# A change to a kernel

A Trainium2 kernel in Tile. Each change is traced through the code before it is run; then its result is given, and at the end why.

## The inputs

From the reference program:

~~~python
D_MODEL = 1024
BATCH = 1
SEQ = 256
DEPTH = 2
CHUNK = 64
GLA_HEADS = 4
GLA_DK = 64
GLA_DV = 128
GLA_RANK = 16
GLA_TAU = 16.0
RET_HEADS = 4
RET_DK = 128
RET_DV = 128
ROPE_BASE = 10000.0
D_FF = 2816
N_EXPERTS = 8
TOP_K = 2
D_FF_EXPERT = 1408
EPS = 1e-6
GLA_QK = GLA_HEADS * GLA_DK
GLA_V = GLA_HEADS * GLA_DV
RET_QK = RET_HEADS * RET_DK
RET_V = RET_HEADS * RET_DV
MIX_WIDTH = GLA_V + RET_V
IN_SPLITS = (GLA_QK, GLA_QK, GLA_V, GLA_V, GLA_RANK, RET_QK, RET_QK, RET_V, RET_V)
IN_WIDTH = sum(IN_SPLITS)
N_DENSE = (DEPTH + 1) // 2
N_MOE = DEPTH // 2
F32 = jnp.float32
GRID_W = 64
CTX_LEN = 256
N_MIXERS = 2
N_A = (DEPTH + 1) // 2
N_B = DEPTH // 2
N_MOD = 9
CONV_DIM = D_MODEL
CONV_W = 3
MLA_HEADS = 8
QK_NOPE = 128
QK_ROPE = 64
QK_HEAD = QK_NOPE + QK_ROPE
V_HEAD = 128
Q_LORA = 256
KV_LORA = 128
QK_SCALE = QK_HEAD ** -0.5
Q_BLOCK = 128
_drawn_inputs = setup_inputs
def setup_inputs(seed=0):
    out = dict(first_inputs(seed))
    for name, value in second_inputs(seed + 1).items():
        if name != "x":
            out[name + "_2"] = value
    return out
def setup_inputs(seed=0):
    import zlib
    import numpy as np
    out = dict(_drawn_inputs(seed))
    spreads = {}
    factors = {'norm_mix_g': 3.217,
     'norm_ffn_g': 2.972,
     'gla_b_alpha': 4.737,
     'gla_norm_g': 8.0,
     'ret_gn_g': 4.397,
     'ret_gn_b': 4.259,
     'ctx_2': 4.111,
     'mla_g_qa_2': 8.0,
     'mla_g_kva_2': 6.75,
     'mla_g_q_2': 8.0,
     'mla_g_k_2': 8.0}
    for name, (base, spread) in spreads.items():
        noise = np.random.default_rng([zlib.crc32(name.encode()), seed]).standard_normal(out[name].shape)
        drawn = base * np.exp(spread * noise) if base else spread * noise
        out[name] = __import__('jax').numpy.asarray(drawn.astype(out[name].dtype))
    for name, factor in factors.items():
        out[name] = (out[name] * factor).astype(out[name].dtype)
    return out
~~~

## The kernel

This version passes the check below. Parts that the changes do not touch are left out, as marked.

~~~python
from contextlib import ExitStack
import numpy as np
import concourse.bass as bass
import concourse.tile as tile
from concourse import mybir
from concourse._compat import with_exitstack
F32 = mybir.dt.float32
F32R = mybir.dt.float32r
I32 = mybir.dt.int32
AF = mybir.ActivationFunctionType
OP = mybir.AluOpType
AX = mybir.AxisListType
D = 1024
KD = 8
TOK = 256
# ... lines 16 to 25 left out
VECS = [("norm_mix_g", 16), ("norm_ffn_g", 16), ("final_g", 8), ("gla_norm_g", 8), ("ret_gn_g", 8), ("ret_gn_b", 8),
        ("g_norm_2", 48), ("sc_conv_2", 24), ("mla_g_qa_2", 2), ("mla_g_kva_2", 1), ("mla_g_q_2", 2), ("mla_g_k_2", 2),
        ("b_mod_2_0", 72), ("ada_b", 96), ("b_mod_2_1", 72), ("c", 8)]
NV = sum(n for _, n in VECS)
class Stream:
    def __init__(self, nc, raw, split, nraw, nsplit):
        self.nc, self.raw, self.split = nc, raw, split
        self.nraw, self.nsplit = nraw, nsplit
        self.units, self.steps, self.deferred, self.behind, self.lows = [], [], [], [], []
    def step(self, units, fn, late=False, after=0, keep=False):
        self.steps.append((len(self.units), len(units), fn, late, keep))
        self.units += units
# ... lines 38 to 46 stand in the diff
    def run(self):
        nc, U = self.nc, self.units
        order = [i for i, u in enumerate(U) if u[1]]
        rank = {u: r for r, u in enumerate(order)}
        raws, parts = {}, {}
        st = dict(load=0, prep=0, early=0, used=0)
        freed = [False] * len(U)
        seq, held = [], []
        for i, u in enumerate(U):
            if self.behind[i]:
                held.append([i, self.behind[i]])
                continue
            seq.append(i)
# ... lines 60 to 64 left out
        def loads():
            while st["load"] < len(U):
# ... lines 67 to 71 left out
                a, b = src.shape[1], src.shape[2]
                t = self.raw.tile([128, 2048], F32, name="raw")
                v = t[:, :a * b].rearrange("p (a b) -> p a b", a=a)
# ... lines 75 to 81 stand in the diff
                assert st["load"] > before
            v = raws.pop(i)
            a, b = v.shape[1], v.shape[2]
            layout = U[i][2] if len(U[i]) > 2 else None
            if layout is not None:
                b = layout[0]
            hi = self.split.tile([128, 2048], F32R, name="whi")
# ... lines 89 to 95 stand in the diff
                    self.lows.append(lambda ld=ld, sv=sv, hd=hd: nc.vector.tensor_sub(ld, sv, hd.bitcast(F32)))
                else:
                    nc.vector.tensor_sub(ld, sv, hd.bitcast(F32))
            parts[i] = (h, l)
            if split_later:
# ... lines 101 to 114 stand in the diff
            st["early"] = n
            st["used"] += n
# ... lines 117 to 123 stand in the diff
            loads()
            need = [i for i in range(a, a + n) if U[i][1]]
            if need:
                preps(rank[need[-1]] + 1)
                if not late:
                    preps(len(order))
            got = []
            for i in range(a, a + n):
                if U[i][1]:
                    got.append(parts.pop(i))
                else:
                    assert i in raws
                    got.append(raws.pop(i))
# ... lines 137 to 155 left out
class Weight:
    def __init__(self, a, ap, units):
        self.a, self.ap, self.units = a, ap, units
    def __getitem__(self, i):
        return Weight(self.a[i], self.ap, self.units)
    def unit(self, k0, k1, c0, c1):
# ... lines 162 to 164 left out
def kmajor(w, k0, k1, c0, c1):
    if isinstance(w, Weight):
        return w.unit(k0, k1, c0, c1)
    return w[k0 * 128:k1 * 128, c0:c1].rearrange("(k p) n -> p k n", p=128)
@with_exitstack
def body(ctx: ExitStack, tc: tile.TileContext, A: dict, out: bass.AP):
# ... lines 171 to 173 left out
    cst = ctx.enter_context(tc.tile_pool(name="cst", bufs=1))
    rawp = ctx.enter_context(tc.tile_pool(name="rawp", bufs=5))
    splp = ctx.enter_context(tc.tile_pool(name="splp", bufs=3))
    tmp = ctx.enter_context(tc.tile_pool(name="tmp", bufs=5))
    ctx.enter_context(tc.manual_schedule())
    S = Stream(nc, rawp, splp, 5, 3)
    mm = nc.tensor.matmul
    def bank():
        return ps_a.tile([128, 512], F32, name="acc")
    def tbank():
        return ps_t.tile([128, 512], F32, name="tb")
    def T():
        return tmp.tile([128, 512], F32, name="T")
    ident = cst.tile([128, 128], F32, name="ident")
    conds = [cst.tile([128, D], F32, name=f"cond{i}") for i in range(2)]
# ... lines 189 to 208 left out
    def vc(name, i, n=1):
        return VT[:, col[name] + i:col[name] + i + n]
    nc.scalar.activation(conds[0], conds[0], AF.Silu)
    def second_conds():
        for t, name in zip(conds, ("c_2", "c_ctx_2")):
            nc.gpsimd.dma_start(t, A[name].to_broadcast([128, D]))
            nc.scalar.activation(t, t, AF.Silu)
    MOD = {}
    queue = []
    def getmod(*key):
        return MOD[key]
    def column(w, cond, bias, out, last=True):
        nc.vector.tensor_tensor_reduce(w if last else T().bitcast(mybir.dt.bfloat16), w, cond, 1.0, bias, OP.mult,
                                       OP.add, out)
    def mod_steps(key, unit, bias, nvec):
        state = {}
        def mk(u):
            def fn(raw):
                if u == 0:
                    state["m"] = cst.tile([128, nvec, KD], F32, name="mod" + "_".join(map(str, key)))
                for j in range(2):
                    m = 2 * u + j
                    for i in range(nvec):
                        column(raw[:, j], conds[i], vc(bias[0], bias[1] + m), state["m"][:, i, m:m + 1],
                               i == nvec - 1)
                if u == 3:
                    MOD[key] = state["m"]
# ... lines 236 to 252 stand in the diff
            while queue[0][1] is None:
                S.step([], queue.pop(0)[2])
            key, src, fn = queue.pop(0)
            S.step([(src, False)], fn, after=2)
    def need(key):
        while any(q[0] == key for q in queue):
            fill(1)
    def warm(n):
# ... lines 261 to 269 stand in the diff
    def rate(r):
        pace["rate"], pace["due"] = r, 0.0
    def do(fn):
        S.step([], fn)
    H = [cst.tile([128, KD, TOK], F32, name=f"H{i}") for i in range(2)]
    def rsqrt_ops(ms, n):
        y = tmp.tile([128, 32], F32, name="rs", bufs=2)[:, :n]
# ... lines 277 to 305 left out
    class Stat:
        def __init__(self, off):
            self.off = off
            self.s = slice(off, off + TOK)
            self.H = H[off // TOK]
            self.pend = self.R = None
# ... lines 312 to 324 left out
        def mm(self):
            self.p = tbank()
            self.sums(self.p, 0, [accs[:, self.s], self.pend])
        def sums(self, p, b0, src):
            src = [x for x in src if x is not None]
            for j, t_ in enumerate(src):
                for t in range(2):
                    mm(p[:, blk(b0 + t)], t_[:, blk(t)], ones, start=(j == 0 and t == 0 and b0 == 0),
                       stop=(j == len(src) - 1), skip_group_check=True)
# ... lines 334 to 338 left out
        def rs(self):
            for op in self.rs_ops():
                op()
        def spread(self):
            self.R = tbank()
            bcast(self.R, [self.r[:, t:t + 1].to_broadcast([128, 128]) for t in range(2)])
# ... lines 345 to 364 left out
    class Final(Stat):
        def __init__(self):
            super().__init__(0)
            self.acc2 = cst.tile([128, TOK], F32, name="acc2")
            self.sq, self.n = [], 0
# ... lines 370 to 374 left out
        def take(self):
            if self.n == 0 and self.sq:
                self.p = tbank()
            for i, sq in enumerate(self.sq):
                for t in range(2):
                    mm(self.p[:, blk(i % 2 * 2 + t)], sq[:, blk(t)], ones, start=(self.n == 0), stop=True,
                       skip_group_check=True)
                    self.n += 1
            self.sq = []
        def mm(self):
            self.take()
        def rs(self):
            v = self.p.rearrange("p (t c) -> p t c", c=128)[:, :, 0]
            ms = tmp.tile([128, 32], F32, name="ms", bufs=2)
            nc.vector.tensor_scalar(ms[:, 0:2], v[:, 0:2], 1.0 / D, EPS, op0=OP.mult, op1=OP.add)
            nc.vector.tensor_scalar(ms[:, 2:4], v[:, 2:4], 1.0 / D, None, op0=OP.mult)
            nc.vector.scalar_tensor_tensor(ms[:, 2:4], ms[:, 0:2], EPS, ms[:, 2:4], op0=OP.mult, op1=OP.add)
            self.r = rsqrt(ms[:, 0:4], 4)
        def spread(self):
            self.R = tbank()
            bcast(self.R, [self.r[:, i:i + 1].to_broadcast([128, 128]) for i in (2, 3, 0, 1)])
            nc.scalar.copy(self.acc2, self.R[:, TOK:])
# ... lines 397 to 413 left out
        mm(o, whi, xhi, start=first, stop=False, skip_group_check=True)
        mm(o, whi, xlo, start=False, stop=False, skip_group_check=True)
        mm(o, wlo, xhi, start=False, stop=last, skip_group_check=True)
    def dot_x(o, xhi, xlo, whi, wlo, first, last):
        mm(o, xhi, whi, start=first, stop=False, skip_group_check=True)
        mm(o, xhi, wlo, start=False, stop=False, skip_group_check=True)
        mm(o, xlo, whi, start=False, stop=last, skip_group_check=True)
# ... lines 421 to 427 left out
    def out_proj(st, w, nk, T_, resid, k0=0, split=False, hook=None, between=None, kouter=False, late=False):
        kg = [(max(k, 0), k + 4) for k in range(-(-nk % 4), nk, 4)]
        holds = [{}, {}]
        order = [(cg, gi) for gi in range(len(kg)) for cg in range(2)] if kouter else \
            [(cg, gi) for cg in range(2) for gi in range(len(kg))]
        if True:
            for cg, gi in order:
# ... lines 435 to 471 left out
                act([kmajor(w, k0 + ka, k0 + kb, cg * 512, cg * 512 + 512)], fn,
                    late=late if cg == 1 and gi == len(kg) - 1 else False, quiet=kouter or cg == 1 and (split or gi == len(kg) - 1))
                if between is not None and cg == 0 and gi == 0:
                    do(between)
    def swiglu(st, T_, nff, w1, w3, w2, resid, entry, gp, hook=None):
# ... lines 477 to 494 left out
                    def fn(p1, p3, n=n):
                        st["g"] = gp()
                        nh_ = T_ // TOK
                        B = [[bank() for _ in range(2)] for _ in range(nh_)]
                        def mm_half(h, kcs):
                            for kc in kcs:
                                for i, (whi, wlo) in enumerate((p1, p3)):
                                    for j in range(n):
                                        dot_w(B[h][i][:, half(j)], whi[:, kc, blk(j)], wlo[:, kc, blk(j)],
                                              st["a"][0][:, kc, half(h)], st["a"][1][:, kc, half(h)],
                                              first=(kc == 0 and j == 0), last=(kc == KD - 1))
                        entry(mm_half, lambda h: evac(B[h][0], B[h][1], 0, n, h * TOK, TOK))
# ... lines 507 to 540 left out
    def entry_of(st, stats, ab, units=2):
# ... lines 542 to 605 left out
    def mixer(l, s_in, ab, resid):
        w = A["w_in"][l]
        st, m = {}, {}
        P = {}
# ... lines 610 to 643 left out
        units = [kmajor(w, 0, KD, 1536, 1664), kmajor(w, 0, KD, 0, 256)]
        if l == 0:
# ... lines 646 to 659 left out
                def fn(raw):
                    if k == 0:
                        xs["b"] = bank()
                    for j in range(4):
                        mm(xs["b"][32 * j:32 * j + 32, :], xs["c"][:, k, :], raw[:, 0, j * 512:(j + 1) * 512],
                           start=(k == 0), stop=(k == KD - 1), skip_group_check=True)
                    if then is not None:
                        then()
# ... lines 668 to 670 left out
            def go():
                row = T()
# ... lines 673 to 676 left out
                nc.vector.tensor_add(mod.rearrange("p (j q) -> p j q", j=4),
                                     p.rearrange("p (q j i) -> p i j q", q=4, j=4)[:, 0],
                                     vc("ada_b", 0, 2 * KD).rearrange("p (j q) -> p j q", j=4))
                nc.vector.scalar_tensor_tensor(A_, A_, 1.0, vc("norm_mix_g", 0, KD), op0=OP.add, op1=OP.mult)
                for k in range(KD + 1):
                    if k < KD:
                        t = xs["t", k] = T()[:, :TOK]
                        nc.vector.tensor_scalar(t, xs["v", k], A_[:, k:k + 1], mod[:, k:k + 1], op0=OP.mult, op1=OP.add)
                        nc.scalar.copy(st["a"][0][:, k], t)
# ... lines 686 to 688 left out
                S.free(2)
                S.ahead(2)
                first_out()
            do(condition)
            for k in range(KD):
                row_step(k, {0: first_stats, 2: normed}.get(k))
                if k == 4:
                    S.step([(u, True, None) for u in units], keep, late="none", keep=True)
            do(go)
        else:
            def first(pa, pq):
# ... lines 700 to 706 stand in the diff
                    for k in range(KD):
# ... lines 708 to 715 stand in the diff
                    whi, wlo = part
                    if u == 0:
                        hold[0], hold[1] = bank(), bank()
                    for b in range(2):
                        for k in range(4):
                            kc = 4 * u + k
                            dot_x(hold[b], st["a"][0][:, kc, blk(b)], st["a"][1][:, kc, blk(b)], whi[:, k], wlo[:, k],
                                  first=(kc == 0), last=(kc == KD - 1))
# ... lines 724 to 733 stand in the diff
                mm(z[:, b * 256:(b + 1) * 256], m["ga"][0:17, blk(b)], m["wal"][0:17, :],
                   start=(b == 0), stop=True, skip_group_check=True)
            e = T()
            nc.scalar.activation(e, z, AF.Abs)
            nc.scalar.activation(e, e, AF.Exp, scale=-1.0)
            nc.scalar.activation(e, e, AF.Ln, bias=1.0)
            m["la"] = P["p"].tile([128, 512], F32, name="la")
            nc.vector.scalar_tensor_tensor(m["la"], z, 0.0, e, op0=OP.min, op1=OP.subtract)
        def b_piece():
            b = bank()
            first = True
            for t in range(2):
                for p in range(2):
                    mm(b[:, p * 256 + t * 128:p * 256 + t * 128 + 128],
                       m["la"][:, t * 256 + p * 128:t * 256 + p * 128 + 128], m["K"][:, 0:128],
                       start=first, stop=True, skip_group_check=True)
                    first = False
            mt = lambda name: P["p"].tile([128, 512], F32, name=name)
            nc.sync.dma_start(m["dec"], A["consts"][:, C_DEC:C_DEC + 1536].rearrange("p (h c) -> p h c", h=4))
            bs = T()
            nc.scalar.copy(bs, b)
# ... lines 755 to 773 left out
        def score_piece():
            m["S"] = P["p"].tile([128, 1536], F32, name="S")[:, 0:1024].rearrange("p (h t) -> p h t", h=2)
# ... lines 776 to 855 left out
            def fn(b, o):
                x = o.rearrange("p (h c) -> p h c", h=4)
                x1, x2 = x[:, :, 0:64], x[:, :, 64:128]
                c = trig[:, 0, b][:, None, :].to_broadcast([128, 4, 64])
                s = trig[:, 1, b][:, None, :].to_broadcast([128, 4, 64])
                ta, tb = T(), T()
                va = ta.rearrange("p (u h c) -> p u h c", u=2, h=4)
                vb = tb.rearrange("p (u h c) -> p u h c", u=2, h=4)
                nc.vector.tensor_mul(va[:, 0], x1, c)
                nc.vector.tensor_mul(va[:, 1], x2, c)
                nc.vector.tensor_mul(vb[:, 0], x2, s)
                nc.vector.tensor_mul(vb[:, 1], x1, s)
                tag = f"rq{b}" if name == "rq" else "qk"[b]
                r = P["p"].tile([128, 512], F32, name=tag).rearrange("p (h u c) -> p h u c", h=4, u=2)
                nc.gpsimd.tensor_sub(r[:, :, 0], va[:, 0], vb[:, 0])
                nc.gpsimd.tensor_add(r[:, :, 1], va[:, 1], vb[:, 1])
                m[name, b] = r.rearrange("p h u c -> p h (u c)")
            return fn
        def rot_tr(name, scale):
            def fn():
                m[name] = P["p"].tile([128, 4, 256], F32, name=f"{name}T")
                for b in range(2):
                    t = tbank()
                    for h in range(4):
                        nc.tensor.transpose(t[:, blk(h)], m[name, b][:, h], ident)
                    nc.scalar.activation(m[name][:, :, blk(b)], t.rearrange("p (h t) -> p h t", h=4), AF.Copy, scale=scale)
            return fn
        def ret_scores():
            m["sd"] = P["p"].tile([128, 1536], F32, name="S").rearrange("p (h t) -> p h t", h=4)
            for h in range(4):
                bk = bank()
                mm(bk[:, 0:256], m["rk"][:, h, 0:128], m["rq"][:, h, :], start=True, stop=True, skip_group_check=True)
                mm(bk[:, 256:384], m["rk"][:, h, 128:256], m["rq"][:, h, 128:256], start=False, stop=True,
                   skip_group_check=True)
                nc.vector.tensor_mul(m["sd"][:, h], bk[:, :384], m["dec"][:, h])
        def ret_o():
            m["or"] = P["p"].tile([128, 2, 512], F32, name="or")
            for i in range(2):
                o = bank()
                for j in range(2):
                    h = 2 * i + j
                    mm(o[:, half(j)], m["rv", 0][:, blk(h)], m["sd"][:, h, 0:256], start=(j == 0), stop=False,
                       skip_group_check=True)
# ... lines 899 to 909 left out
        def r_norm2():
            for i in range(2):
                R = tbank()
                bcast(R, [m["rrs"][:, i * 4 + t:i * 4 + t + 1].to_broadcast([128, 128]) for t in range(4)])
                t = T()
                nc.vector.tensor_mul(t, m["or"][:, i], R)
                for j in range(2):
                    h = 2 * i + j
                    v = t[:, half(j)]
                    nc.scalar.activation(v, v, AF.Identity, scale=vc("ret_gn_g", 4 * l + h), bias=vc("ret_gn_b", 4 * l + h))
                    nc.vector.tensor_mul(v, v, gated("srg", h))
                    split_to(st["g"][0][:, 4 + h], st["g"][1][:, 4 + h], v)
        def silu_to(dst, i):
            def fn(o):
                m[dst, i] = P["p"].tile([128, 512], F32, name={"sg0": "sg0", "sg2": "qf", "srg0": "kb", "srg2": "rq0"}[f"{dst}{i}"])
                nc.scalar.activation(m[dst, i], o, AF.Silu)
            return fn
        def gated(dst, hd):
            return m[dst, hd // 2 * 2][:, half(hd % 2)]
        def rv_out(b, o):
# ... lines 930 to 942 stand in the diff
        do(rot_tr("rq", 128.0 ** -0.5))
# ... lines 944 to 957 stand in the diff
        do(close_pool)
    def moe(s_in, s_out, ab, resid):
        st, m = {}, {}
        P = {}
        W1, W3, W2 = A["moe_w1"][0], A["moe_w3"][0], A["moe_w2"][0]
        U1, U3, U2 = A["u_moe_w1"][0], A["u_moe_w3"][0], A["u_moe_w2"][0]
        def begin():
            p = P["p"] = open_pool("moe")
            m["hn"] = [p.tile([128, 2, D], F32R, name=f"hn{i}") for i in range(2)]
            m["ig"] = p.tile([128, 2, 136], F32, name="ig")
            m["K"] = const(p, C_LT, C_P)
            m["slot"] = p.tile([128, 2, NE], F32, name="slot")
            q = P["q"] = open_pool("moe_a")
# ... lines 971 to 990 stand in the diff
            for k in range(KD):
                dot_w(lg[:, 0:256], m["rp"][0][:, k], m["rp"][1][:, k], st["a"][0][:, k], st["a"][1][:, k],
                      first=(k == 0), last=(k == KD - 1))
            m["lt"] = T()[0:NE, 0:256]
            nc.scalar.copy(m["lt"], lg[0:NE, 0:256])
# ... lines 996 to 1001 stand in the diff
                for j in range(4):
                    nc.tensor.transpose(t[:, blk(j)], st["a"][i][:, 4 * g + j, blk(b)].bitcast(F32), ident)
                (nc.vector.tensor_copy if g and (i or b) else nc.scalar.copy)(m["hn"][i][:, b, g * 512:(g + 1) * 512], t)
        def choose():
            p = tbank()
            for b in range(2):
                nc.tensor.transpose(p[:, b * NE:(b + 1) * NE], m["lt"][:, blk(b)], ident[0:NE, 0:NE])
# ... lines 1009 to 1012 left out
            big = T()[:, 0:128].rearrange("p (b e f) -> p b e f", b=2, e=NE)
            eq = T()[:, 0:128].rearrange("p (b e f) -> p b e f", b=2, e=NE)
# ... lines 1015 to 1019 left out
            nc.vector.tensor_mul(eq, eq, ltm)
            nc.vector.tensor_add(big, big, eq)
# ... lines 1022 to 1027 stand in the diff
            sel = m["sel"]
            ls = m["K"][:, C_LS - C_LT:C_LS - C_LT + 128]
            parts = [[(ls, 0)], [(ones, 0), (ls, 1)], [(ones, 0), (ones, 1)]]
            for i, terms in enumerate(parts):
                for j, (a, b) in enumerate(terms):
                    mm(p[:, i * NE:(i + 1) * NE], a, sel[:, b], start=(i == 0), stop=(j == len(terms) - 1),
                       skip_group_check=True)
# ... lines 1035 to 1046 left out
            for b in range(2):
                nc.scalar.activation(e[:, b], L[:, b], AF.Exp, bias=sm[:, b:b + 1])
# ... lines 1049 to 1055 left out
        def rest():
            n = nc.values_load(m["mi"][0:1, 0:1], min_val=0, max_val=TOK)
            with tc.If(n > 128):
                with tc.tile_pool(name="rest", bufs=1) as r:
                    over = r.tile([128, 2, NE], F32, name="over")
                    nc.vector.scalar_tensor_tensor(over, m["slot"], 127.5, m["ig"][:, :, 128:136], op0=OP.is_gt, op1=OP.mult)
                    for e in range(NE):
# ... lines 1063 to 1067 left out
                        for f in range(11):
                            parts = []
                            for i, src in enumerate((kmajor(W1[e], 0, KD, f * 128, f * 128 + 128),
                                                     kmajor(W3[e], 0, KD, f * 128, f * 128 + 128),
                                                     W2[e][f * 128:(f + 1) * 128, :].rearrange("p (k n) -> p k n", n=128))):
                                raw = r.tile([128, KD, 128], F32, name="raw")
                                nc.gpsimd.dma_start(raw, src)
                                hi = r.tile([128, KD, 128], F32R, name=f"hi{i}")
                                lo = r.tile([128, KD, 128], F32R, name=f"lo{i}")
                                split_to(hi, lo, raw)
                                parts.append((hi, lo))
                            hb = tbank()
# ... lines 1080 to 1084 left out
                            nc.scalar.activation(s, hb[:, half(0)], AF.Silu)
# ... lines 1086 to 1088 left out
                            split_to(gh, gl, s)
                            for c in range(KD):
                                dot_w(ob[c // 2][:, half(c % 2)], parts[2][0][:, c], parts[2][1][:, c], gh, gl,
# ... lines 1092 to 1098 stand in the diff
            io = m["K"][:, C_IO - C_LT:C_IO - C_LT + 128][:, None, None, :].to_broadcast([128, 2, 2, 128])
            nc.vector.tensor_tensor(oh, io, m["slot"][:, :, 2 * p:2 * p + 2][:, :, :, None].to_broadcast([128, 2, 2, 128]),
                                    op=OP.is_equal)
# ... lines 1102 to 1104 left out
        def back(p):
            m["oht", p] = P["p"].tile([128, 2, TOK], F32R, name="oht", bufs=2)
            m["gs", p] = P["p"].tile([128, 2], F32, name="gs", bufs=2)
            for i in range(2):
                t = tbank()
                tv = t[:, 0:272].rearrange("p (b c) -> p b c", b=2)
                for b in range(2):
                    mm(tv[:, b], m["oh"][:, b, i].bitcast(F32), m["ig"][:, b], start=(b == 0), stop=True,
                       skip_group_check=True)
                nc.scalar.copy(m["oht", p][:, i].rearrange("p (b c) -> p b c", b=2), tv[:, :, 0:128])
                e = 2 * p + i
                nc.vector.tensor_reduce(m["gs", p][:, i:i + 1], tv[:, :, 128 + e], axis=AX.X, op=OP.add)
        def gather(p, i, c2):
            o = bank()
# ... lines 1119 to 1125 left out
        def scatter(p, c2, then=None):
# ... lines 1127 to 1149 left out
        def at(e, u, fn):
            plan.setdefault((e, u), []).append(fn)
        def turn(c, n, v, e):
            def fn():
                t = tbank()
                for j in range(n):
                    nc.tensor.transpose(t[:, blk(j)], v[:, blk(j)], ident)
                hi, lo = m["g", e]
                tv = t[:, :n * 128].rearrange("p (k s) -> p k s", k=n)
                split_to(hi[:, c:c + n], lo[:, c:c + n], tv)
# ... lines 1160 to 1175 left out
                        def fn(part, e=e, p=p, i=i, cg=cg, n=n, nm=nm, u=u, hold=hold, idx=cg * 4 + (nm == 3) * 2 + u):
                            whi, wlo = part
                            if idx == 0:
                                m["g", e] = [P["p"].tile([128, 11, 128], F32R, name=f"g{q}") for q in range(2)]
                            if u == 0:
                                hold[nm] = bank()
                            xh, xl = m["xg", e]
                            for k in range(4):
                                kc = 4 * u + k
                                dot_x(hold[nm][:, :n * 128], xh[:, kc], xl[:, kc], whi[:, k], wlo[:, k],
                                      first=(kc == 0), last=(kc == KD - 1))
                            for f in plan.pop((e, idx), []):
                                f()
                            if nm == 3 and u == 1:
                                s, v = T()[:, :n * 128], T()[:, :n * 128]
                                nc.scalar.activation(s, hold[1][:, :n * 128], AF.Silu)
                                nc.vector.tensor_mul(v, s, hold[3][:, :n * 128])
                                at(e, idx + 1, turn(4 * cg, n, v, e))
# ... lines 1194 to 1223 left out
    class Halves:
        def __init__(self, *parts):
            self.parts = list(parts)
# ... lines 1227 to 1234 left out
    def mla(ab, stats, resid):
        P = {}
        st, m = {}, {}
# ... lines 1238 to 1296 left out
        def normed():
            rs, p = m["rs"], P["b"]
# ... lines 1299 to 1328 left out
        def uq(part0, part1):
            parts = (part0, part1)
            pq = tbank()
            sums = None
            for h2 in range(4):
# ... lines 1334 to 1349 left out
                sums = (h2, pq, sn, stl)
# ... lines 1351 to 1443 left out
        def qfin(h2):
            rs = m["qrs"]
# ... lines 1446 to 1455 left out
        def kfin(h2):
            rs = m["krs"]
# ... lines 1458 to 1492 left out
        def attend(h, pt):
            if h == 4:
                st["g"][0].parts.append(P["b"].tile([128, 4, TOK], F32R, name="qn0"))
# ... lines 1496 to 1534 left out
    def conv(stats, ab, resid, hook):
        P = {}
        st, m = {}, {}
# ... lines 1538 to 1547 left out
        for m2 in range(4):
# ... lines 1549 to 1579 left out
            def unit(nm, m2=m2):
                c0 = {"b": 0, "c": D, "u": 2 * D}[nm] + m2 * 256
                return kmajor(w, 0, KD, c0, c0 + 256)
            if m2 == 0:
                def fn(pc_, pu, alloc=alloc, products=products, out_c=out_c, out_u=out_u):
                    alloc("c")
                    alloc("u")
                    def mm_half(h, kcs):
                        for kc in kcs:
                            products("c", pc_, half(h), [kc])
                            products("u", pu, half(h), [kc])
                    entry_of(st, stats, ab)(mm_half)
                    out_c()
                    out_u()
# ... lines 1594 to 1612 left out
    def ffn(name, stats, ab, w1, w3, w2, resid, hook=None):
        P = {}
        st = {}
# ... lines 1616 to 1632 left out
    def taker(s):
        def hook():
            s.mm()
            s.rs()
        return hook
    nc.sync.dma_start(H[0], A["xt"])
    s_a = Stat(0)
    def first_stats():
        s_a.p = tbank()
        for k in range(KD):
            sq = T()[:, :TOK]
            nc.scalar.activation(sq, H[0][:, k], AF.Square)
            for t in range(2):
                mm(s_a.p[:, blk(t)], sq[:, blk(t)], ones, start=(k == 0 and t == 0), stop=(k == KD - 1),
                   skip_group_check=True)
        s_a.rs()
        s_a.spread()
    stat = s_a
    s_c = Stat(TOK)
    def squares(a, b):
        for k in range(a, b):
            s_c.add(k)
        if b == KD:
            s_c.flush()
        else:
            S.later(1, lambda: squares(b, min(b + 3, KD)))
# ... lines 1659 to 1665 stand in the diff
        def ab_of(which, l=l, cols=cols):
            def fn():
                if which not in cols:
                    g = vc("norm_mix_g" if which == 0 else "norm_ffn_g", 8 * l, 8)
                    cols[which] = [(scale_cols(f"1{l}{which}", g, getmod(1, l, 3 * which + 1)[:, 0]),
                                    getmod(1, l, 3 * which)[:, 0])]
# ... lines 1672 to 1678 stand in the diff
        for v in (2, 3, 4):
            need((1, l, v))
        r2 = resid_of(lambda l=l: [getmod(1, l, 5)[:, 0]], [s_n])
        if l == 0:
            rate(0.88)
# ... lines 1684 to 1691 stand in the diff
    do(stat.mm)
    do(stat.rs)
    stats = [stat, s_c]
    for l in range(2):
        cols = {}
        def ab_of2(which, n=2, l=l, cols=cols):
            def fn():
                if which not in cols:
                    cols[which] = [(scale_cols(f"2{l}{which}{i}", vc("g_norm_2", 24 * l + 8 * which, 8),
                                               getmod(2, l, 3 * which + 1)[:, i]), getmod(2, l, 3 * which)[:, i])
                                   for i in range(n)]
                return cols[which]
            return fn
        def gate_of(which, n=2, l=l, cols=cols):
            def fn():
                k = ("g", which)
                if k not in cols:
                    g = getmod(2, l, 3 * which + 2)
                    cols[k] = [g[:, i] if which == 1 else half_cols(f"2{l}{which}{i}", g[:, i]) for i in range(n)]
                return cols[k]
# ... lines 1712 to 1749 left out
def _constants():
# ... lines 1751 to 1769 left out
    rows = (t // 64).astype(np.float32)
# ... lines 1771 to 1776 left out
    lg = np.log(1.0 - 2.0 ** (-5.0 - np.arange(4)))
    s = t[:, None]
    d = t[None, :]
    for h in range(4):
        m = np.where(s // 64 == d // 64, np.exp(lg[h] * np.abs(d - s)), np.where(s // 64 < d // 64,
                     np.exp(lg[h] * np.abs(d - s)), 0.0))
# ... lines 1783 to 1786 left out
def _vectors(inputs):
    v = np.zeros((NV, 128), np.float32)
    r = 0
    for name, n in VECS:
        if name.startswith("b_mod_2_"):
            a = np.asarray(inputs["b_mod_2"])[int(name[-1])]
        else:
            a = np.asarray(inputs[name]).reshape(-1)
        if name in ("mla_g_q_2", "mla_g_k_2"):
            a = np.concatenate([a, a[128:192]])
        v[r:r + n] = a.reshape(n, 128)
        r += n
# ... lines 1799 to 1814 stand in the diff
    nc = _bacc.Bacc("TRN2", target_bir_lowering=False, num_devices=1)
# ... lines 1816 to 1821 stand in the diff
    for name, a in named:
        arrays[f"in_{name}_dram"] = a
        aps[name] = nc.dram_tensor(f"in_{name}_dram", a.shape, mybir.dt.from_np(a.dtype), kind="ExternalInput").ap()
    out = nc.dram_tensor("out_0_dram", (128, KD, TOK), F32, kind="ExternalOutput").ap()
    units = []
    wts = nc.dram_tensor("in_wts_dram", (N_UNITS, 128, 2048), F32, kind="ExternalInput").ap()
    for name in _UNITS:
        aps[name] = Weight(np.asarray(inputs[name]), wts, units)
    for name in ("moe_w1", "moe_w3", "moe_w2"):
        aps["u_" + name] = Weight(np.asarray(inputs[name]), wts, units)
    with tile.TileContext(nc) as tc:
        body(tc, aps, out)
    packed = np.zeros((N_UNITS, 128, 2048), np.float32)
    assert len(units) == N_UNITS, len(units)
    for i, u in enumerate(units):
# ... lines 1837 to 1839 left out
    return np.ascontiguousarray(r.results[0]["out_0_dram"].transpose(2, 1, 0)).reshape(1, TOK, D)
~~~

## The check

Each version is built for the chip and then run in the instruction-level simulator with its race detector on. The run must end, and the outputs must be finite and agree with the reference within bounds. A version can fail by a data race, a semaphore race, a deadlock, NaN or inf, wrong values, a read of memory that it has not written, or a refusal by the build. The simulator fills memory that was never written with NaN and refuses most reads of bytes that still belong to an earlier tile. Tile gives a tile its slot at its first write; tiles of one tag take their slots in the order in which the code first writes them, while other ready work may be reordered; a deadlock over slots is found when the kernel is built. The race detector takes semaphore waits and drains, with what follows from them, as order. Queue order serves between TensorE's matmuls and transposes, except in the row-tile case below; on another engine it does not order a compute instruction's write after an earlier compute instruction's read, whatever the distance. It also counts as data races, when nothing orders them, two engines on one PSUM bank and 32-partition quadrant, reads included; two matmuls from different row tiles of one tiling mode into one bank and quadrant; and two Pool instructions in which different Q7 cores both read or both write the same 16 partitions, the cores being counted from each operand's start partition. A wait on an engine's compute instruction covers its earlier compute instructions. Most reads of SBUF or PSUM bytes last written under another tensor's name are refused, padding included.

## Change 1, to the kernel above

~~~diff
--- before.py
+++ after.py
@@ -38,9 +38,10 @@
         self.behind += [after] * len(units)
     def later(self, n, fn):
         self.deferred.append([n, fn])
-    def low(self):
-        while self.lows:
+    def low(self, n=None):
+        while self.lows and n != 0:
             self.lows.pop(0)()
+            n = None if n is None else n - 1
     def settle(self):
         while self.deferred:
             self.deferred.pop(0)[1]()
@@ -75,7 +76,7 @@
                 nc.sync.dma_start(v, src)
                 raws[i] = v
                 st["load"] += 1
-        def prep(i, split_later=False):
+        def prep(i, split_later=False, pieces=0):
             while i not in raws:
                 before = st["load"]
                 loads()
@@ -89,7 +90,15 @@
             lo = self.split.tile([128, 2048], F32R, name="wlo")
             h = hi[:, :a * b].rearrange("p (a b) -> p a b", a=a)
             l = lo[:, :a * b].rearrange("p (a b) -> p a b", a=a)
-            for pick in (layout[1] if layout is not None else [None]):
+            if pieces:
+                for j in range(pieces):
+                    q = slice(j * a // pieces, (j + 1) * a // pieces)
+                    def piece(q=q):
+                        nc.scalar.copy(h[:, q], v[:, q])
+                        nc.vector.tensor_sub(l[:, q], v[:, q], h[:, q].bitcast(F32))
+                    self.lows.append(piece)
+                split_later = True
+            for pick in (layout[1] if layout is not None else [None]) if not pieces else ():
                 hd, ld, sv = (h, l, v) if pick is None else (pick[0](h), pick[0](l), pick[1](v))
                 nc.scalar.copy(hd, sv)
                 if split_later:
@@ -101,14 +110,14 @@
                 self.lows.append(lambda: freed.__setitem__(i, True))
             else:
                 freed[i] = True
-        def preps(limit, split_later=False):
+        def preps(limit, split_later=False, pieces=0):
             while st["prep"] < len(order) and st["prep"] < st["used"] + self.nsplit and st["prep"] < limit:
                 i = order[st["prep"]]
                 if i not in raws:
                     loads()
                     if i not in raws:
                         return
-                prep(i, split_later)
+                prep(i, split_later, pieces)
                 st["prep"] += 1
                 loads()
         def done(n):
@@ -117,7 +126,8 @@
         def free(n):
             st["used"] += n
         self.done, self.free = done, free
-        self.ahead = lambda n=len(order), split_later=False: preps(min(len(order), st["prep"] + n), split_later)
+        self.ahead = lambda n=len(order), split_later=False, pieces=0: preps(min(len(order), st["prep"] + n),
+                                                                             split_later, pieces)
         for a, n, fn, late, keep in self.steps:
             if n:
                 self.low()
@@ -236,17 +246,41 @@
             return fn
         for u in range(4):
             queue.append((key, A["modt"][unit + u].rearrange("p (a b) -> p a b", a=2), mk(u)))
-    unit = 8
+    unit = 16
     for blk_ in (1, 2):
         nv = 6 if blk_ == 1 else 9
         for l in range(2):
-            for v in range(2 if blk_ == 1 and l == 0 else 0, nv):
+            for v in range(2 if l == 0 else 0, nv):
                 name = "ada_b" if blk_ == 1 else f"b_mod_2_{l}"
                 off = (48 * l if blk_ == 1 else 0) + 8 * v
                 mod_steps((blk_, l, v), unit, (name, off), 1 if blk_ == 1 or (l == 1 and v >= 5) else 2)
                 unit += 4
         if blk_ == 1:
             queue.append(("conds", None, second_conds))
+    class Rows:
+        def __init__(self, cond, unit):
+            self.cond, self.unit = cond, unit
+        def step(self, k, then=None, after=0):
+            def fn(raw):
+                if k == 0:
+                    self.b = bank()
+                for j in range(4):
+                    mm(self.b[32 * j:32 * j + 32, :], self.cond()[:, k, :], raw[:, 0, j * 512:(j + 1) * 512],
+                       start=(k == 0), stop=(k == KD - 1), skip_group_check=True)
+                if then is not None:
+                    then()
+            S.step([(A["modt"][self.unit + k].rearrange("p (o n) -> p o n", o=1), False)], fn, after=after)
+        def columns(self, dst, bias, n):
+            row = T()
+            nc.scalar.copy(row, self.b)
+            p = tbank()
+            for q in range(4):
+                nc.tensor.transpose(p[:, q * 128:(q + 1) * 128], row[:, q * 128:(q + 1) * 128], ident)
+            for i in range(n):
+                d = dst if n == 1 else dst[:, i]
+                nc.vector.tensor_add(d.rearrange("p (j q) -> p j q", j=4),
+                                     p.rearrange("p (q j i) -> p i j q", q=4, j=4)[:, i],
+                                     bias.rearrange("p (j q) -> p j q", j=4))
     pace = {"rate": 0.0, "due": 0.0}
     def fill(n):
         for _ in range(min(n, len(queue))):
@@ -261,9 +295,11 @@
         p = bank()
         for _ in range(n):
             mm(p[:, 0:128], ones, ones, start=True, stop=True, skip_group_check=True)
-    def act(units, fn, layout=None, late=False, quiet=False):
+    def act(units, fn, layout=None, late=False, quiet=False, mods=None):
         pace["due"] += pace["rate"]
-        if pace["due"] >= 1 and not quiet:
+        if mods is not None:
+            fill(mods)
+        elif pace["due"] >= 1 and not quiet:
             fill(1)
             pace["due"] -= 1
         S.step([(u, True, layout) for u in units], fn, late)
@@ -700,7 +736,7 @@
                 entry_of(st, [s_in], ab, 0)(lambda h, kcs: first_products(pa, pq, kcs))
                 first_out()
             act(units, first, late=True, quiet=True)
-        def stat_w(c0, fn_out, quiet=False):
+        def stat_w(c0, fn_out, n=0):
             def fn(part):
                 o = bank()
                 for j in range(2):
@@ -708,8 +744,8 @@
                         dot_w(o[:, half(j)], part[0][:, k, blk(j)], part[1][:, k, blk(j)],
                               st["a"][0][:, k], st["a"][1][:, k], first=(k == 0 and j == 0), last=(k == KD - 1))
                 fn_out(o)
-            act([kmajor(w, 0, KD, c0, c0 + 256)], fn, quiet=quiet)
-        def stat_x(c0, fn_out, *mid):
+            act([kmajor(w, 0, KD, c0, c0 + 256)], fn, mods=(1 - l) * n)
+        def stat_x(c0, fn_out, *mid, n=(0, 1)):
             hold = {}
             def mk(u):
                 def fn(part):
@@ -724,10 +760,10 @@
                         if u == 1:
                             fn_out(b, hold[b])
                 return fn
-            act([kmajor(w, 0, 4, c0, c0 + 512)], mk(0))
+            act([kmajor(w, 0, 4, c0, c0 + 512)], mk(0), mods=(1 - l) * n[0])
             if mid:
                 mid[0](mid[1])
-            act([kmajor(w, 4, 8, c0, c0 + 512)], mk(1))
+            act([kmajor(w, 4, 8, c0, c0 + 512)], mk(1), mods=(1 - l) * n[1])
         def z_piece():
             z = bank()
             for b in range(2):
@@ -930,13 +966,13 @@
             m["rv", b] = P["p"].tile([128, 512], F32, name=("kf", "qb")[b])
             nc.scalar.copy(m["rv", b], o)
         do(z_piece)
-        stat_w(256, lambda o: nc.scalar.copy(m["k"], o))
+        stat_w(256, lambda o: nc.scalar.copy(m["k"], o), 1)
         if l == 0:
             do(angles)
         do(b_piece)
         stat_x(1552, rot_out("rq"))
         do(kd_piece)
-        stat_x(512, lambda b, o: nc.scalar.copy(m["gv"][:, b], o))
+        stat_x(512, lambda b, o: nc.scalar.copy(m["gv"][:, b], o), n=(0, 2))
         do(score_piece)
         stat_x(2064, rot_out("rk"))
         do(state_piece)
@@ -944,14 +980,18 @@
         stat_w(1024, silu_to("sg", 0))
         do(go_piece)
         do(rot_tr("rk", 1.0))
-        stat_x(2576, rv_out, do, ret_scores)
+        if l == 1:
+            need((1, 1, 5))
+            while queue and queue[0][1] is None:
+                do(queue.pop(0)[2])
+        stat_x(2576, rv_out, do, ret_scores, n=(2, 1))
         do(g_norm1)
-        stat_w(1280, silu_to("sg", 2))
+        stat_w(1280, silu_to("sg", 2), 2)
         do(ret_o)
-        stat_w(3088, silu_to("srg", 0))
+        stat_w(3088, silu_to("srg", 0), 2)
         do(r_center)
         do(g_norm2)
-        stat_w(3344, silu_to("srg", 2), True)
+        stat_w(3344, silu_to("srg", 2))
         do(r_norm1)
         need((1, l, 2))
         out_proj(st, A["w_out"][l], KD, TOK, resid, between=r_norm2, kouter=True, late="none" if l == 1 else False)
@@ -971,20 +1011,30 @@
             st["a"] = a_tiles(q, TOK)
             rw = q.tile([128, KD, NE], F32, name="rw")
             nc.gpsimd.dma_start(rw, A["router_w"][0].rearrange("(k p) e -> p k e", p=128))
-            warm(8)
-            s_in.mm()
-            s_in.rs()
-            warm(8)
+            m["c"] = q.tile([128, KD, 32], F32, name="c")
+            nc.gpsimd.memset(m["c"], 0.0)
+            cc = T()[:, 0:2 * KD].rearrange("p (i k) -> p i k", i=2)
+            nc.gpsimd.dma_start(cc, A["ccol"][:, 1:3])
+            nc.scalar.activation(m["c"][:, :, 0:2].rearrange("p k i -> p i k"), cc, AF.Silu)
             rp = m["rp"] = [q.tile([128, KD, 128], F32R, name=f"rp{i}") for i in range(2)]
             for t in rp:
                 nc.gpsimd.memset(t.bitcast(F32), 0.0)
             nc.scalar.copy(rp[0][:, :, 0:NE], rw)
             nc.vector.tensor_sub(rp[1][:, :, 0:NE], rw, rp[0][:, :, 0:NE].bitcast(F32))
-            S.ahead(2, True)
         do(begin)
+        rows = Rows(lambda: m["c"], KD)
+        def row_steps(a, b):
+            for k in range(a, b):
+                rows.step(k)
+        def sums():
+            s_in.mm()
+            s_in.rs()
+        row_steps(0, 2)
+        do(sums)
+        row_steps(2, 4)
+        do(s_in.spread)
+        row_steps(4, 6)
         def logits():
-            s_in.spread()
-            warm(10)
             for _ in s_in.modulate(st["a"][0], st["a"][1], *ab()[0]):
                 pass
             lg = bank()
@@ -996,6 +1046,7 @@
             for b in range(2):
                 nc.scalar.copy(m["ig"][:, b, 0:128], ident)
         do(logits)
+        row_steps(6, 8)
         def tokens(i, b):
             for g in range(2):
                 t = bank()
@@ -1022,6 +1073,10 @@
             sel = m["sel"] = q.tile([128, 2, NE], F32, name="sel")
             nc.vector.tensor_reduce(sel, big, axis=AX.X, op=OP.add)
             nc.vector.tensor_scalar(sel, sel, 1.5, None, op0=OP.is_lt)
+            t = cst.tile([128, 2, 2 * KD], F32, name="mod2_0_0")
+            rows.columns(t, vc("b_mod_2_0", 0, 2 * KD), 2)
+            for v in range(2):
+                MOD[2, 0, v] = t[:, :, v * KD:(v + 1) * KD]
         do(choose)
         def slots():
             p = tbank()
@@ -1092,7 +1147,8 @@
                                       first=(f == 0 and c % 2 == 0), last=(f == 10))
                         for c in range(KD):
                             resid(c, ob[c // 2][:, half(c % 2)], 0, False)
-        do(lambda: warm(24))
+        do(lambda: S.ahead(2, True))
+        do(lambda: warm(36))
         do(rest)
         def lists(p):
             oh = P["p"].tile([128, 2, 2, 128], F32R, name="oh")
@@ -1659,7 +1715,7 @@
     def context():
         nc.sync.dma_start(H[1], A["ctxt"])
         S.later(6, lambda: squares(0, 2))
-    at = [i for i, q in enumerate(queue) if q[0] == (2, 0, 0)][0]
+    at = [i for i, q in enumerate(queue) if q[0] == (2, 0, 2)][0]
     queue[at:at] = [("ctx", None, context)]
     for l in range(2):
         cols = {}
@@ -1672,7 +1728,7 @@
                 return cols[which]
             return fn
         s_f, s_n = Stat(0), (Stat(0) if l == 0 else Final())
-        rate(1.0 if l == 0 else 0.67)
+        rate(0.0)
         for v in range(2):
             need((1, l, v))
         mixer(l, stat, ab_of(0), resid_of(lambda l=l: [getmod(1, l, 2)[:, 0]], [s_f]))
@@ -1684,8 +1740,6 @@
             ffn("ffn_a", [s_f], ab_of(1), A["ffn_w1"][0], A["ffn_w3"][0], A["ffn_w2"][0], r2)
         else:
             need((1, 1, 5))
-            for v in range(2):
-                need((2, 0, v))
             rate(0.0)
             moe(s_f, s_n, ab_of(1), r2)
         stat = s_n
@@ -1799,16 +1853,19 @@
     return np.ascontiguousarray(v.T)
 def _transposed(t):
     return np.ascontiguousarray(np.asarray(t)[0].reshape(TOK, KD, 128).transpose(2, 1, 0))
+def _conditions(inputs):
+    return np.ascontiguousarray(np.stack([np.asarray(inputs[n]).reshape(KD, 128) for n in ("c", "c_2", "c_ctx_2")])
+                                .transpose(2, 0, 1))
 def _modulations(inputs):
-    u = []
+    u, rows = [], []
     for name in ("ada_w", "w_mod_2"):
         for l, w in enumerate(np.asarray(inputs[name])):
             t = w.T
-            if name == "ada_w" and l == 0:
-                u.append(w[:, :2 * D].reshape(KD, 128, 2 * D))
+            if l == 0:
+                rows.append(w[:, :2 * D].reshape(KD, 128, 2 * D))
                 t = t[2 * D:]
             u.append(t.reshape(-1, 2, 128, D).transpose(0, 2, 1, 3).reshape(-1, 128, 2 * D))
-    return np.concatenate(u)
+    return np.concatenate(rows + u)
 def kernel(**inputs):
     import concourse.bacc as _bacc
     from concourse.bass_utils import run_bass_kernel_spmd as _run
@@ -1816,6 +1873,7 @@
     arrays, aps = {}, {}
     named = [(n, np.ascontiguousarray(inputs[n])) for n in _INS] + [("consts", _constants()), ("vecs", _vectors(inputs)),
                                                                     ("modt", _modulations(inputs)),
+                                                                    ("ccol", _conditions(inputs)),
                                                                     ("xt", _transposed(inputs["x"])),
                                                                     ("ctxt", _transposed(inputs["ctx_2"])),
                                                                     ("c_ctx_2", np.asarray(inputs["c_ctx_2"]).reshape(1, D))]
~~~

### Trace

1. Hunks in order. `low` takes a count. `prep`/`preps`/`ahead` take `pieces`, default 0. The modulation queue starts at unit 16 and skips vectors 0 and 1 of (2,0). New class `Rows`: one "acc" bank, a T, one "tb" bank, raw units of modt. `act` takes `mods`; `stat_w`/`stat_x` pass it. The mixer adds `need((1, 1, 5))` plus a drain of None entries at l==1. The moe `begin` loses its warms, `sums` and `ahead`, and gains `m["c"]` and `cc`. Row steps are interleaved. `choose` gains `rows.columns` and two MOD entries. `ahead(2, True)` moves before `rest`, where `warm(24)` becomes `warm(36)`. The "ctx" entry goes before (2,0,2). Rates change. The host adds ccol and reorders modt.

2. `low(n=None)`: the loop runs while lows is non-empty and n != 0; None stays None, so all drain as before. In `prep` with pieces=0 the pick loop takes the old iterable through `... if not pieces else ()`. No printed caller passes pieces. Nothing alters here.

3. Do host and device agree on modt? `_modulations` puts rows of ada l=0 at units 0..7 and rows of w_mod_2 l=0 at 8..15. Then come ada l=0 with t[2*D:], 4 vectors of 4 units (16..31); ada l=1, 24 units (32..55); w_mod_2 l=0, 7 vectors, 28 units (56..83); l=1, 36 units. The device starts at 16 and for l==0 uses range(2, nv) in both blocks: (1,0,2) at 16, (1,1,0) at 32, (2,0,2) at 56, (2,1,0) at 84. Equal. `Rows(lambda: m["c"], KD)` reads 8+k: unit 8 for k=0, 11 for k=3, 15 for k=7. Each is w[k*128:(k+1)*128, 0:2048], contraction rows on partitions.

4. Is the condition vector right? `_conditions` stacks c, c_2, c_ctx_2 as [3,8,128], transposed to [128,3,8]. `A["ccol"][:, 1:3]` is [128,2,8] = (c_2, c_ctx_2), the order of `second_conds`. Element (p,i,k) is c_i[k*128+p]. It goes by DMA into `cc` [128,2,8]; Silu then writes `m["c"][:, :, 0:2]` viewed as p i k, also [128,2,8]. The other 30 columns are zero from `nc.gpsimd.memset(m["c"], 0.0)`, traced earlier on the same tile, so Tile orders it before the Silu and both before the matmuls. Every byte of `m["c"]` is written under its own name.

5. Row matmuls: stationary `cond()[:, k, :]` [128,32], moving 512 fp32, output `self.b[32*j:32*j+32, :]`. Four outputs in four quadrants of one bank. By the Trainium skill's PSUM page, a first matmul clears written bits for its bank and the quadrants it writes, so start at k=0 for j=1 leaves j=0 alone. Do the four count as different row tiles? The contraction is 128 partitions from 0 in each, so only the column tile differs. All 128 partitions of 512 columns are written before `nc.scalar.copy(row, self.b)`.

6. `columns`: block q transposed gives p[x, q*128 + 32*j + i] = row value i at column j*512 + q*128 + x. "p (q j i) -> p i j q" with q=4, j=4 leaves i=32; `[:, i]` is [128,4,4]. The destination `dst[:, i]` is [128,16] as (j q), index 4j+q, hence vector (4j+q)//8 and chunk (4j+q)%8. For j=0,q=0 column 0; j=1,q=3 column 896, index 7; j=3,q=3 column 1920, index 15. Bias `vc("b_mod_2_0", 0, 16)` has the same index. One PSUM input on VectorE, legal. MOD[2,0,v] = t[:, :, 8v:8v+8] is [128,2,8], the shape `getmod(2, l, ...)[:, i]` expects. Name "mod2_0_0" is no longer made by `mod_steps`, since v starts at 2.

7. Can the long-held bank self.b deadlock? It is first written at row step 0 and last read in `choose`. Between row step 0 and `choose` come `sums` (tbank), `spread` (tbank), `logits` with one `bank()` for lg, and rows 1..7. `tokens` takes banks, but between its body and `do(choose)` the printed text has no call of it. So one other acc tile is first written before `choose`, and it is read in `logits`. `ret_scores` needs one bank while `stat_x` holds two, so the pool has at least three. Up to `choose`, closed without a wrap.

8. "tb" bank: `s_in.spread` now writes R two row steps before `modulate` reads it; no tbank user lies in rows 4 and 5. `self.r` (tag rs, bufs 2) lives from `sums` to `spread` over rows 2 and 3, where nothing in rows computes an rsqrt. In `choose`, p is read before `columns` takes its own tbank.

9. T slots, bufs 5: `cc` ends at the Silu. `m["lt"]` is held from `logits` to `choose` across rows 6 and 7, which take no T. Could deferred `squares` take T there? `context` calls `S.later(6, ...)`; at the latest it runs just before `stat_x(2576)`. What follows: two stat_x steps and ret_scores, g_norm1, stat_w, ret_o, stat_w and so on, then out_proj. Six steps plus three more calls (2, 5, 8) end in the mixer or out_proj. The body of `add` is left out; within `choose`, `big` and `eq` end before row is written.

10. Queue order at l==1: after `need((1, 1, 5))` the head is "conds", then "ctx" placed before (2,0,2); both are None entries and are run by `do`. All block-1 columns precede `second_conds`, so conds[0] is not overwritten early. If ffn pacing already went past, both `need` and the loop do nothing. `getmod(2,0,0)` no longer comes from the queue; it is set in `choose`, before the second half uses it. A later need of (2,0,0) finds no match and returns.

11. `mods=(1 - l) * n`: at l=1 `fill(0)` does nothing; at l=0 the printed counts sum to about a dozen, within the 40 block-1 units. Then `need((1, l, 2))` and v 3, 4 complete vectors 2 to 4; at l=0 vector 5 is left to the pacing in `ffn_a`, and (1,1,5) is needed again in front of moe. `first` in the mixer keeps its own vectors through `need((1, l, v))`.

12. Raw ring, 5 slots: fill units have after=2, so the up to 24 consecutive ones may load behind two weight units. A weight unit's slot is freed once it is split, a modulation unit's as it is consumed. Row units have after=0 and load in order behind out_proj. Lines 60 to 64 and 67 to 71 are left out.

13. `S.ahead(2, True)` now runs after `choose` in a do step. hi copies are traced before `tc.If`, the subs drain through `low()`, at the latest at the next step with n, which precedes use of parts. If a unit is not raw, `preps` returns. Row steps have no split unit, so `need` is empty and no prep is forced.

14. Space: `m["c"]` adds 8*32*4 = 1024 bytes to moe_a; the mod tile is 128 bytes, same as the two it replaces. The pool total cannot be formed. `m["c"]` is last read at row 7, before `choose` still allocates in q, so q is open.

15. Weighing: no printed line leads to a failure. The riskiest access is the copy of `self.b` in `choose`, a bank held across `logits`; it likely closes with the four quadrant writes and the single other `bank()` in `logits`. Residual risks are hidden pool totals and load order. The forecast is a pass.

Verdict before the run: it passes the check (chance of passing: 80 in 100).

### Result

The version passed the check. It also gave the right result on a Trainium2 chip.

## Why change 1 passed

A near version read memory that it had not written, or went out of bounds:

~~~text
RuntimeError: Attempt to read data for sbuf tensor cond1_77 (id: 8) accessed memory that's uninitialized
~~~

From that version to this one:

~~~diff
--- before.py
+++ after.py
@@ -256,4 +256,6 @@
                 mod_steps((blk_, l, v), unit, (name, off), 1 if blk_ == 1 or (l == 1 and v >= 5) else 2)
                 unit += 4
+        if blk_ == 1:
+            queue.append(("conds", None, second_conds))
     class Rows:
         def __init__(self, cond, unit):
@@ -980,6 +982,7 @@
         do(rot_tr("rk", 1.0))
         if l == 1:
-            do(context)
-            do(second_conds)
+            need((1, 1, 5))
+            while queue and queue[0][1] is None:
+                do(queue.pop(0)[2])
         stat_x(2576, rv_out, do, ret_scores, n=(2, 1))
         do(g_norm1)
@@ -1711,7 +1714,8 @@
             S.later(1, lambda: squares(b, min(b + 3, KD)))
     def context():
-        assert not any(q[0][0] == 1 for q in queue)
         nc.sync.dma_start(H[1], A["ctxt"])
         S.later(6, lambda: squares(0, 2))
+    at = [i for i, q in enumerate(queue) if q[0] == (2, 0, 2)][0]
+    queue[at:at] = [("ctx", None, context)]
     for l in range(2):
         cols = {}
@@ -1733,10 +1737,8 @@
         r2 = resid_of(lambda l=l: [getmod(1, l, 5)[:, 0]], [s_n])
         if l == 0:
-            rate(1.0)
+            rate(0.88)
             ffn("ffn_a", [s_f], ab_of(1), A["ffn_w1"][0], A["ffn_w3"][0], A["ffn_w2"][0], r2)
         else:
             need((1, 1, 5))
-            for v in range(2):
-                need((2, 0, v))
             rate(0.0)
             moe(s_f, s_n, ab_of(1), r2)
~~~

The weak place is the order between the modulation queue and the two condition tiles. Block 2 entries call `column(raw[:, j], conds[i], ...)` with `nvec` up to 2, so they read `conds[1]`. The only printed write to it is in `second_conds`. Block 1 has `nvec` 1 and never reads it.

The line that protects the order is `queue.append(("conds", None, second_conds))`, placed after all block 1 entries. `fill` first runs every entry at the head of the queue whose source is None, so no block 2 column can come before `second_conds`, however far the pacing goes. Where pacing has not reached it, `need((1, 1, 5))` and the drain loop run it in the second mixer, after the last block 1 column.

The near version lacked that entry and ran `do(second_conds)` at a fixed place in the mixer at `l == 1`. Its message names `cond1_77` as uninitialized, so a block 2 column read it earlier. The likely reader is in `ffn_a`: the printed counts pop 12 of 40 block 1 units before it, and its `rate(1.0)` can run past the other 28. The count of its steps is left out. Whether `rate(0.88)` without the queue entry would pass was not run.

The trace in hindsight. The forecast was right. Step 10 decided it by setting out the queue order, but it argued only that `conds[0]` is not overwritten early; the first write of `conds[1]`, which the near version missed, was not tested. Step 11 counted the mixer's units and not those paced in `ffn_a`. Step 15 ranked the bank of `self.b` as riskiest.

Step 9 is loose in "plus three more calls (2, 5, 8)", where 2, 5 and 8 are the ends of the three calls: `squares(0, 2)` is the delayed call itself, so two more follow, `squares(2, 5)` and `squares(5, 8)`, three in all.

Step 12 counts too many with "up to 24 consecutive ones" for the new `need((1, 1, 5))`: `need((1, l, v))` for v 0 and 1 stands before the mixer, so at most the 16 units of (1, 1, 2) to (1, 1, 5) are left for it.

Step 9 rested on the unseen body of `add`, step 12 on the left-out loader lines, and step 14 on an unformed space total; the result settles those doubts for this version.

To carry over. When a change repaces work drawn from a queue, check that each write that later entries depend on stands in the queue ahead of them, or at a fixed program point that the pacing cannot pass.
